# A change to a kernel

A Trainium2 kernel in Tile. Each change is traced through the code before it is run; then its result is given, and at the end why.

## The inputs

From the reference program:

~~~python
D_MODEL = 1024
BATCH = 1
SEQ = 256
DEPTH = 2
HEAD_DIM = 64
Q_BLOCK = 128
NSA_HEADS = 8
NSA_KV_HEADS = 2
CMP_LEN = 32
CMP_STRIDE = 16
CMP_HIDDEN = 256
SLC_LEN = 64
SLC_TOPN = 16
NSA_WINDOW = 512
FORCE_SCORE = 1e4
SB_HEADS = 4
SWA_HEADS = 4
SWA_KV_HEADS = 2
SWA_WINDOW = 128
NUM_BUCKETS = 32
MAX_DISTANCE = 128
N_BIAS_HEADS = NSA_HEADS + SWA_HEADS
D_FF = 2816
NORM_EPS = 1e-6
NEG_INF = -1e30
N_BRANCHES = 3
SPLIT_SIZES = (
    NSA_HEADS * HEAD_DIM,
    NSA_KV_HEADS * HEAD_DIM, NSA_KV_HEADS * HEAD_DIM,
    NSA_KV_HEADS * HEAD_DIM, NSA_KV_HEADS * HEAD_DIM,
    NSA_KV_HEADS * HEAD_DIM, NSA_KV_HEADS * HEAD_DIM,
    3 * NSA_HEADS,
    SB_HEADS * HEAD_DIM, SB_HEADS * HEAD_DIM, SB_HEADS * HEAD_DIM,
    SWA_HEADS * HEAD_DIM, SWA_KV_HEADS * HEAD_DIM, SWA_KV_HEADS * HEAD_DIM,
    N_BRANCHES * D_MODEL,
)
D_IN = sum(SPLIT_SIZES)
SPLIT_POINTS = tuple(int(p) for p in np.cumsum(SPLIT_SIZES)[:-1])
GRID_W = 64
CTX_LEN = 256
EPS = 1e-6
def setup_inputs(seed=0):
    out = dict(first_inputs(seed))
    for name, value in second_inputs(seed + 1).items():
        if name != "x":
            out[name + "_2"] = value
    return out
def setup_inputs(seed=0):
    import zlib
    import numpy as np
    out = dict(_drawn_inputs(seed))
    spreads = {}
    factors = {'ffn1_norm': 3.906,
     'mix_norm': 3.49,
     'nsa_q_norm': 8.0,
     'nsa_k_norm': 8.0,
     'swa_q_norm': 8.0,
     'swa_k_norm': 8.0,
     'swa_sinks': 62.592,
     'ffn2_norm': 4.733,
     'norm_mix_g_2': 4.305,
     'norm_mlp_g_2': 25.041,
     'hy_conv_b_2': 4.547,
     'attn_sink_2': 8.0,
     'final_g_2': 20.576,
     'ret_log_rate_2': 27.712,
     'od_w_in_2': 8.0,
     'od_w_out_2': 8.0}
    for name, (base, spread) in spreads.items():
        noise = np.random.default_rng([zlib.crc32(name.encode()), seed]).standard_normal(out[name].shape)
        drawn = base * np.exp(spread * noise) if base else spread * noise
        out[name] = jnp.asarray(drawn.astype(out[name].dtype))
    for name, factor in factors.items():
        out[name] = (out[name] * factor).astype(out[name].dtype)
    return out
~~~

## The kernel

This version passes the check below. Parts that the changes do not touch are left out, as marked.

~~~python
import math
from contextlib import ExitStack
import numpy as np
import concourse.bacc as bacc
import concourse.bass as bass
import concourse.tile as tile
from concourse import mybir
from concourse.bass_utils import run_bass_kernel_spmd
F32 = mybir.dt.float32
F32R = mybir.dt.float32r
AF = mybir.ActivationFunctionType
ALU = mybir.AluOpType
# ... lines 13 to 15 left out
D = 1024
S = 256
F1 = 2816
F2 = 4096
NEG = -1e30
EPS = 1e-6
L = 256
HALF = (slice(0, 64), slice(64, 128))
# ... lines 24 to 30 stand in the diff
FFN_MORE = dict(wraw=3, whi=1, wlo=1)
MIX_MORE = dict(whi=1, wlo=1)
def consts():
    c = {}
    p = np.arange(128)
    c["ident"] = np.eye(128, dtype=np.float32)
# ... lines 37 to 78 left out
    ang = ((np.float32(2.0 * math.pi) * tl).astype(np.float32) * bands[None, :]).astype(np.float32).astype(np.float64)
    c["hyz"] = np.ascontiguousarray(np.concatenate([tl, np.cos(ang), -np.sin(ang)], 1).astype(np.float32).T)
    c["hyt"] = np.ascontiguousarray(-tl.reshape(2, 128).T)
    return c
class Net:
    def __init__(self, ctx, nc, tc, a):
# ... lines 85 to 97 stand in the diff
        return t
    def load_const(self, name):
        src = self.a["c_" + name]
        t = self.const.tile(list(src.shape), F32, name="k_" + name)
        self.nc.gpsimd.dma_start(t, src)
        return t
    def setup(self):
# ... lines 105 to 111 stand in the diff
        nc.sync.dma_start(self.x[:, :, 0:512], xs[:, :, 0:512])
        self.ident = self.const.tile([128, 128], F32, name="k_ident")
        nc.scalar.dma_start(self.ident, a["c_ident"])
        v0 = self.act.tile([16, 128], F32, name="v0")
        nc.scalar.dma_start(v0, a["ffn1_norm"].rearrange("l (k d) -> (l k) d", d=128))
        nc.sync.dma_start(self.x[:, :, 512:1024], xs[:, :, 512:1024])
        ps = self.tp.tile([128, 16], F32, name="tp")
        nc.tensor.transpose(ps, v0, self.ident[:16, :16])
# ... lines 120 to 125 left out
    def setup_loads(self):
        nc, a = self.nc, self.a
        ld = nc.gpsimd.dma_start
        va = self.act.tile([128, 128], F32, name="junk", bufs=2)
# ... lines 130 to 146 left out
        vb = self.act.tile([128, 128], F32, name="junk", bufs=2)
# ... lines 148 to 160 left out
    def setup_rest(self):
        nc = self.nc
        va, vb = self.raw_rows
        ps = self.tp.tile([128, 2, 128], F32, name="tp")
        nc.tensor.transpose(ps[:, 0], va, self.ident)
        nc.tensor.transpose(ps[:, 1], vb, self.ident)
# ... lines 167 to 172 left out
    def background(self, steps, tiles=1, wait=0):
        self.fill, self.rate = steps, len(steps) / tiles
        self.credit = -wait * self.rate
    def tick(self):
        self.credit += self.rate
        while self.fill and self.credit >= 1.0:
            self.credit -= 1.0
            self.fill.pop(0)()
    def drain_fill(self):
        while self.fill:
            self.fill.pop(0)()
    def gain(self, name, l):
        if name == "ffn1_norm":
            return self.v0[:, 8 * l:8 * l + 8]
# ... lines 187 to 193 stand in the diff
        return pool.tile(shape, F32 if name == "wraw" else F32R, name=name, bufs=bufs)
    def more_weights(self, pool=None, **k):
        self.more_pool, self.more, self.turn = pool, k, {}
    def wload(self, src, k0, nk, c0, cn):
        nc = self.nc
        shape = [128, 2, 512] if cn > 256 else [128, 4, 256]
        raw = self.wtile("wraw", shape)
        hi = self.wtile("whi", shape)
        lo = self.wtile("wlo", shape)
        sl = (slice(None), slice(0, nk), slice(0, cn))
# ... lines 204 to 215 stand in the diff
        step = 2 if cn > 256 else 4
        return [(k0, min(step, nk - k0)) for k0 in range(0, nk, step)]
    def gemm(self, lhs, nk, src, c0, cn, nt, k_base=0, mid=None, done=None, skew=(False, False), turn=0):
        nc = self.nc
        out = [self.acc.tile([128, 512], F32, name="acc") for _ in range(nt)]
# ... lines 221 to 246 stand in the diff
                nc.tensor.matmul(o, h, wl, start=False, stop=False)
                nc.tensor.matmul(o, l, wh, start=False, stop=kt == end)
                if done and kt == end:
                    done(t, out[t])
            i += n
        return out
    def gemm_t(self, hT, nk, src, c0, cn, tok, skew=False, whole=False):
        nc = self.nc
        nt = tok.stop - tok.start
        per = 512 // nt
        banks = [self.acc.tile([128, per, nt], F32, name="acc") for _ in range(cn // 128 // per)]
        out = [banks[c // per][:, c % per] for c in range(cn // 128)]
# ... lines 259 to 265 stand in the diff
            part = []
            for k0, m in plan[i:i + n]:
                hi, lo = self.wload(src, k0, m, c0, cn)
                part += [(k0 + j, hi[:, j], lo[:, j]) for j in range(m)]
            last = i + n == len(plan)
# ... lines 271 to 277 stand in the diff
                order = [(k, c, slice(0, nt)) for k in part for c in cols]
            for (kt, wh, wl), c, q in order:
                cs = slice(c * 128, c * 128 + 128)
                ts = slice(tok.start + q.start, tok.start + q.stop)
                o = out[c][:, q]
                st, en = kt == 0 and q.start == 0 and c % per == 0, kt == nk - 1
                nc.tensor.matmul(o, wh[:, cs], xh[:, kt, ts], start=st, stop=False, skip_group_check=skew_or_pair)
                nc.tensor.matmul(o, wl[:, cs], xh[:, kt, ts], start=False, stop=False, skip_group_check=skew_or_pair)
                nc.tensor.matmul(o, wh[:, cs], xl[:, kt, ts], start=False, stop=en, skip_group_check=skew_or_pair)
            i += n
        return (out, banks) if whole else out
    def rstd(self, ss, n, inv_n, out=None):
        nc = self.nc
        ms = self.sm.tile([128, 32], F32, name="ms")
        nc.vector.tensor_scalar(ms[:, :n], ss, inv_n, EPS, op0=ALU.mult, op1=ALU.add)
        r = out if out is not None else self.sm.tile([128, 32], F32, name="rs")
        nc.gpsimd.tensor_tensor(r[:, :n], ms[:, :n], self.mhalf[:, :n], op=ALU.pow)
        return r
    def row_stats(self, x, ss, i, nt=2, c0=0, cn=512):
        nc = self.nc
        for t in range(nt):
            junk = self.act.tile([128, 512], F32, name="junk", bufs=2)
            nc.scalar.activation(junk[:, :cn], x[:, t, c0:c0 + cn], AF.Square, accum_out=ss[:, t, i:i + 1])
    def row_rstd(self, ss):
        nt = ss.shape[1]
        s2 = self.sm.tile([128, 4], F32, name="s2")
        self.nc.vector.tensor_reduce(s2[:, :nt], ss, axis=AX.X, op=ALU.add)
        return self.rstd(s2[:, :nt], nt, 1.0 / D)
    def split_T(self, x, h, w, hi, lo):
        nc = self.nc
        for kp in (2 * h, 2 * h + 1):
            ps = self.tp.tile([128, 2, 256], F32, name="tp")
            for j in range(2):
                for t in range(2):
                    kt = 2 * kp + j
                    nc.tensor.transpose(ps[:, j, t * 128:t * 128 + 128], x[:, t, kt * 128:kt * 128 + 128], self.ident)
            if w is None:
                ks = slice(2 * kp, 2 * kp + 2)
                nc.scalar.copy(hi[:, ks], ps)
                nc.vector.tensor_sub(lo[:, ks], ps, hi[:, ks].bitcast(F32))
                continue
            for j in range(2):
                kt = 2 * kp + j
                nc.scalar.activation(hi[:, kt], ps[:, j], AF.Copy, scale=w[:, kt:kt + 1])
                nc.vector.scalar_tensor_tensor(lo[:, kt], ps[:, j], w[:, kt:kt + 1], hi[:, kt].bitcast(F32),
                                               op0=ALU.mult, op1=ALU.subtract)
    def prep(self, x, w):
        h = self.hp.tile([128, 2, 8, 256], F32R, name="hA")
        hi, lo = h[:, 0], h[:, 1]
        ss = self.sm.tile([128, 2, 2], F32, name="ss")
        def piece(c0, cn):
            h = c0 // 512
            self.split_T(x, h, w, hi, lo)
            self.row_stats(x, ss, h, c0=h * 512)
        def finish():
# ... lines 333 to 371 stand in the diff
                f()
        return piece, finish
    def residual(self, x, lhs, nk, src, f, nxt=None, first=None):
        nc = self.nc
        for h in range(2):
            def done(t, acc):
                xs = x[:, t, h * 512:h * 512 + 512]
                nc.vector.scalar_tensor_tensor(xs, acc, f, xs, op0=ALU.mult, op1=ALU.add)
            self.gemm(lhs, nk, src, h * 512, 512, 2, done=done, mid=(lambda: nxt[0](0, 512)) if nxt and h == 1 else None if h else first)
        if nxt:
            nxt[0](512, 512)
    def ffn(self, x, pre, wg, wu, wd, nxt, hook):
        nc, tc = self.nc, self.tc
        lhs, r = pre[1]()
        with tc.tile_pool(name="ffn", bufs=2) as fp, tc.tile_pool(name="fa", bufs=1) as self.ffp:
# ... lines 387 to 389 left out
            def turn(c0, cn, t, av):
                nb = cn // 128
                ps = self.tp.tile([128, 4, 128], F32, name="tp")
                for b in range(nb):
                    nc.tensor.transpose(ps[:, b], av[:, b * 128:b * 128 + 128], self.ident)
                sl = (slice(None), slice(c0 // 128, c0 // 128 + nb), slice(t * 128, t * 128 + 128))
                nc.scalar.copy(ahi[sl], ps[:, :nb])
                nc.vector.tensor_sub(alo[sl], ps[:, :nb], ahi[sl].bitcast(F32))
            late = []
            def turn_late():
                while late:
                    turn(*late.pop(0))
            for c0 in range(0, F1, 512):
                cn = min(512, F1 - c0)
                g = self.gemm(lhs, 8, wg, c0, cn, 2, mid=turn_late)
                u = self.gemm(lhs, 8, wu, c0, cn, 2)
                for t in range(2):
                    sg = fp.tile([128, 512], F32, name="sg")
                    nc.scalar.activation(sg[:, :cn], g[t][:, :cn], AF.Silu, scale=r[:, t:t + 1])
# ... lines 409 to 411 left out
                    late.append((c0, cn, t, av))
# ... lines 413 to 420 left out
    def bias_strips(self):
# ... lines 422 to 424 left out
        with self.tc.tile_pool(name="bs", bufs=1) as bp:
# ... lines 426 to 429 left out
            rb = bp.tile([32, 12], F32, name="rb")
            nc.sync.dma_start(rb, a["rel_bias"])
            ps = self.tp.tile([128, 512], F32, name="tp")
            nc.tensor.matmul(ps[:12, :384], rb, oh, start=True, stop=True)
            row = bp.tile([12, 384], F32, name="brow")
# ... lines 435 to 443 left out
    def head_stats(self, mp, src, n, r):
        nc = self.nc
        ss = self.sm.tile([128, 2, 8], F32, name="hs")
        for t in range(2):
            sq = self.act.tile([128, 8, 64], F32, name="junk", bufs=2)
# ... lines 449 to 456 left out
        acc = self.gemm(lhs, 8, w, c0, cn, 2)
# ... lines 458 to 469 left out
            ps = self.tp.tile([128, 2, 256], F32, name="tp")
# ... lines 471 to 503 left out
        hi = self.hp.tile([128, 8, 512], F32R, name="hA")
        lo = self.hp.tile([128, 8, 512], F32R, name="hB")
# ... lines 506 to 508 left out
        A = self.act.tile([128, 2, 2, 128], F32, name="junk", bufs=2)
        ide = self.ident.rearrange("p (i two) -> p two i", two=2)
        for kv in range(2):
            ps = self.tp.tile([128, 2, 2, 64], F32, name="tp")
# ... lines 513 to 523 left out
        hp = self.tp.tile([128, 256], F32, name="tp")
# ... lines 525 to 527 left out
        def part(kv, q):
            raw = self.wtile("wraw", [128, 4, 256])
            w1 = a["nsa_cmp_%s_w1" % "kv"[kv]][l].rearrange("(j p) m -> p j m", p=128)
            nc.sync.dma_start(raw, w1[:, q * 4:q * 4 + 4])
            for jj in range(4):
                j = q * 4 + jj
                c = 32 * (2 * (j % 2) + kv)
                nc.tensor.matmul(hp[c:c + 32], B[:, j, kv].rearrange("p g n -> p (g n)"), raw[:, jj],
                                 start=j < 2, stop=j >= 14)
# ... lines 537 to 539 left out
            pt = self.tp.tile([128, 2, 2, 32], F32, name="tp")
# ... lines 541 to 546 left out
            po = self.tp.tile([32, 2, 64], F32, name="tp")
# ... lines 548 to 563 left out
            ps = self.tp.tile([128, 2, 16], F32, name="tp")
# ... lines 565 to 572 left out
            ps = self.tp.tile([128, 2, 128], F32, name="tp")
# ... lines 574 to 580 left out
    def put_split(self, hi, lo, src):
        self.nc.scalar.copy(hi, src)
        self.nc.vector.tensor_sub(lo, src, hi.bitcast(F32))
    def nsa(self, mp, t, g, qT, strip, sc, vs, vw, vc, gates, yhi, ylo):
        nc = self.nc
        nk = 128 * (t + 1)
        nb = t + 1
        tok = slice(t * 128, t * 128 + 128)
        S = mp.tile([128, 4, 2, nk], F32, name="big", bufs=4)
        if t == 0:
            ps = [self.tp.tile([128, 2, 2, 128], F32, name="tp") for _ in HALF]
# ... lines 592 to 600 left out
                ps = [self.tp.tile([128, 2, 256], F32, name="tp") for _ in HALF]
# ... lines 602 to 607 left out
        psc = self.tp.tile([128, 2, 32], F32, name="tp")
# ... lines 609 to 617 left out
        sm = self.sm.tile([128, 12], F32, name="sme")
# ... lines 619 to 637 left out
        per = 4 // (2 * nb)
        for h0 in range(0, 4, per):
            ps = self.tp.tile([128, per, 2 * nb, 128], F32, name="tp")
# ... lines 641 to 649 left out
        psc = self.tp.tile([32, 4, 128], F32, name="tp")
# ... lines 651 to 654 left out
        y = self.tp.tile([128, 2, 128], F32, name="tp")
# ... lines 656 to 667 left out
        pa = [self.tp.tile([128, 2, 256], F32, name="tp") for _ in HALF]
        pb = [self.tp.tile([128, 2, 128], F32, name="tp") for _ in HALF]
# ... lines 670 to 682 left out
        nc.scalar.activation(E, E, AF.Exp, scale=-1.0)
# ... lines 684 to 687 left out
            ps = self.tp.tile([128, 2, 256], F32, name="tp")
# ... lines 689 to 691 left out
        ps = self.tp.tile([128, 4, 128], F32, name="tp")
# ... lines 693 to 695 left out
        y = self.tp.tile([128, 2, 256], F32, name="tp")
# ... lines 697 to 706 left out
    def swa(self, mp, t, wqT, strip, wv, sink, yhi, ylo):
        nc = self.nc
        nb = t + 1
        nk = 128 * nb
        tok = slice(t * 128, t * 128 + 128)
        S = mp.tile([128, 4, nk], F32, name="big", bufs=4)
        ps = [self.tp.tile([128, 2, nk], F32, name="tp") for _ in HALF]
# ... lines 714 to 718 left out
        w = self.softmax_sink(S, [S[:, h] for h in range(4)], sink)
# ... lines 720 to 722 left out
        per = 4 // nb
        for h0 in range(0, 4, per):
            ps = self.tp.tile([128, per, nb, 128], F32, name="tp")
            for j in range(per):
                for kb in range(nb):
                    nc.tensor.transpose(ps[:, j, kb], S[:, h0 + j, kb * 128:kb * 128 + 128], self.ident)
            nc.scalar.copy(PT[:, :, h0:h0 + per].rearrange("p b h t -> p h b t"), ps)
        y = self.tp.tile([128, 2, 128], F32, name="tp")
# ... lines 731 to 735 left out
        self.put_split(yhi[:, 6:8, tok], ylo[:, 6:8, tok], y)
    def softmax_sink(self, S, rows, sink):
# ... lines 738 to 740 left out
        nc.vector.tensor_tensor(mx, mx, sink, op=ALU.max)
        nm = self.sm.tile([128, 4], F32, name="snm")
        nc.vector.tensor_scalar(nm, mx, -1.0, None, op0=ALU.mult)
        sm = self.sm.tile([128, 4], F32, name="ssm")
        for h, row in enumerate(rows):
            nc.scalar.activation(row, row, AF.Exp, bias=nm[:, h:h + 1], accum_out=sm[:, h:h + 1])
        es = self.sm.tile([128, 4], F32, name="ses")
        nc.vector.tensor_add(es, sink, nm)
# ... lines 749 to 753 left out
    def mixer(self, x, l, pre, nxt):
        nc, tc, a = self.nc, self.tc, self.a
        lhs, r = pre[1]()
        gain = lambda n: self.va[:, self.vrow[n] + l:self.vrow[n] + l + 1]
        w = a["w_in"][l]
# ... lines 759 to 765 stand in the diff
            kv1 = self.nat(mp, w, 512, 512, lhs, r, "kv1")
            kd = self.normed_k(mp, kv1[:, :, 256:384], "kd")
            self.key_tiles(kd, lambda g: self.KT[:, g, 0], gain("nsa_k_norm"))
            vc = []
            self.background(self.compress(mp, kv1, l, vc), 18)
            sqk = self.nat(mp, w, 1304, 512, lhs, r, "sqk")
            skT = mp.tile([128, 2, 256], F32, name="skT")
            for i in range(2):
                ps = self.tp.tile([128, 2, 256], F32, name="tp")
                for j in range(2):
                    for t in range(2):
                        nc.tensor.transpose(ps[:, j, t * 128:t * 128 + 128], sqk[:, t, i * 256 + j * 128:i * 256 + j * 128 + 128], self.ident)
                if i == 0:
                    nc.vector.tensor_copy(self.SQ, ps)
                else:
                    nc.scalar.activation(skT, ps, AF.Copy, scale=0.125)
# ... lines 782 to 788 left out
            for t in range(2):
                self.swa(mp, t, wqT, ws, wkv[:, :, 128:256], sink, yhi, ylo)
# ... lines 791 to 802 left out
            nc.scalar.activation(gates.rearrange("p t b h -> p t (b h)"), kv2[:, :, 256:280], AF.Tanh, scale=0.5)
# ... lines 804 to 810 left out
            def gate(b, h):
                acc = self.gemm(lhs, 8, w, 2584 + b * 1024 + h * 512, 512, 2)
# ... lines 813 to 819 left out
            def merge(b, h):
                src, k0, nk = ups[b]
                acc = self.gemm(lambda kt, t: (yhi[:, kt, t * 128:t * 128 + 128], ylo[:, kt, t * 128:t * 128 + 128]),
# ... lines 823 to 852 left out
        nc.scalar.activation(th, cv, AF.Tanh, scale=0.5)
# ... lines 854 to 858 left out
        for tok in range(2):
# ... lines 860 to 887 left out
            ps = self.tp.tile([128, 256], F32, name="tp")
# ... lines 889 to 901 left out
        raw = self.act.tile([96, 128], F32, name="modraw", bufs=1)
        bias = self.act.tile([128, 128], F32, name="junk", bufs=2)[:96]
# ... lines 904 to 909 left out
        ps = self.tp.tile([128, 96], F32, name="tp")
# ... lines 911 to 913 left out
        for kind, n in ((1, "norm_mix_g_2"), (4, "norm_mlp_g_2")):
# ... lines 915 to 923 left out
    def add_gated(self, xs, acc, gate):
        nc = self.nc
        tmp = self.act.tile([128, 512], F32, name="junk", bufs=2)[:, :acc.shape[1]]
        nc.vector.tensor_mul(tmp, acc, gate)
        nc.vector.tensor_add(xs, xs, tmp)
# ... lines 929 to 941 left out
    def hyena_filter(self):
# ... lines 943 to 945 left out
        with tc.tile_pool(name="hyf", bufs=1) as hp:
# ... lines 947 to 956 left out
                ps = self.tp.tile([64, 256], F32, name="tp")
# ... lines 958 to 970 left out
                    ps = self.tp.tile([128, 512], F32, name="tp")
# ... lines 972 to 979 left out
            ps = self.tp.tile([128, 4], F32, name="tp")
# ... lines 981 to 992 left out
            pr = self.tp.tile([1, 512], F32, name="tp")
# ... lines 994 to 1004 left out
                    ps = self.tp.tile([128, 512], F32, name="tp")
# ... lines 1006 to 1009 left out
    def even(self, x, ctx, hT, m, new_hT):
# ... lines 1011 to 1014 left out
        with tc.tile_pool(name="even", bufs=1) as ep:
# ... lines 1016 to 1033 left out
                t1 = self.act.tile([128, 8, 2, 16], F32, name="junk", bufs=2)[:, :nh]
                t2 = self.act.tile([128, 8, 2, 16], F32, name="junk", bufs=2)[:, :nh]
# ... lines 1036 to 1049 left out
                ps = self.tp.tile([128, 512], F32, name="tp")
# ... lines 1051 to 1055 left out
                ps = self.tp.tile([128, 512], F32, name="tp")
# ... lines 1057 to 1063 left out
                y = self.tp.tile([128, 4, 128], F32, name="tp")
# ... lines 1065 to 1068 left out
                    rows = [self.tp.tile([128, nk], F32, name="tp") for _ in HALF]
# ... lines 1070 to 1093 left out
                        ps = self.tp.tile([128, per, nb, 128], F32, name="tp")
# ... lines 1095 to 1129 left out
                ps = self.tp.tile([128, 512], F32, name="tp")
# ... lines 1131 to 1140 left out
            for s in range(2):
# ... lines 1142 to 1147 left out
                        ps = self.acc.tile([128, 512], F32, name="acc")
# ... lines 1149 to 1151 left out
                    t1 = self.act.tile([128, 512], F32, name="junk", bufs=2)
                    t2 = self.act.tile([128, 512], F32, name="junk", bufs=2)
# ... lines 1154 to 1159 left out
                for cp in range(2):
                    ps = self.tp.tile([128, 2, 256], F32, name="tp")
                    tmp = self.act.tile([128, 2, 256], F32, name="junk", bufs=2)
# ... lines 1163 to 1171 left out
                    sl = (slice(None), slice(2 * cp, 2 * cp + 2), slice(s * 256, s * 256 + 256))
                    self.put_split(yhi[sl], ylo[sl], tmp)
            gt = ep.tile([128, 2, D], F32, name="b8", bufs=5)
            ga = [self.mod_row(None, 0, tok, 2, gt[:, tok]) for tok in range(2)]
            ylhs = lambda kt, t: (yhi[:, kt, t * 128:t * 128 + 128], ylo[:, kt, t * 128:t * 128 + 128])
            pres = [self.prep_mod(ctx, m, 1, 3, self.b8T(ep)), self.prep_mod(x, m, 0, 3, self.b8T(ep))]
            return self.out_gated(x, ctx, ylhs, 8, a["ev_w_out_2"][0], ga, pres, new_hT, turn=4)
# ... lines 1179 to 1181 left out
    def out_gated(self, x, ctx, lhs, nk, src, rows, pres=None, new_hT=None, after=None, turn=0):
        nt = 4 if ctx is not None else 2
        hT = None
        end = SPLIT[nt] if pres or after else [512]
        for c0, cn in zip([0] + [1024 - sum(end[i:]) for i in range(len(end))], [512] + end):
            last = c0 + cn == D and pres
            if last:
                hT = new_hT()
            def mid():
                for p in pres:
                    p[0](0, 512)
            def done(t, acc):
                if nt == 2:
# ... lines 1195 to 1212 stand in the diff
        w1, w2 = a["mlp_w1_2"][i], a["mlp_w2_2"][i]
        nt = 4 if ctx is not None else 2
        ntok = 128 * nt
        toks = slice(0, 512) if ctx is not None else slice(256, 512)
        nchunk = 4
        with tc.tile_pool(name="mlp", bufs=1) as mp:
            if ctx is not None:
                self.ffp = mp
                def bufs():
                    t = [mp.tile([128, 2, 1024], F32, name="xA%d" % j) for j in range(2)]
# ... lines 1223 to 1233 stand in the diff
                    for i, acc in enumerate(banks):
                        c = slice(i * n, i * n + n)
                        rl = mp.tile([128, n, ntok], F32, name="rl", bufs=2)
                        nc.scalar.activation(rl, acc, AF.Relu)
# ... lines 1238 to 1244 stand in the diff
                pres = make_pres(mp) if last and make_pres else None
                hT2 = self.out_gated(x, ctx, lhs, nchunk * 4, w2[r0:r0 + nchunk * 512], rows, pres, new_hT, after if last else None)
        return hT2
    def odd(self, x, hT, m, new_hT):
        nc, tc, a = self.nc, self.tc, self.a
        w = a["od_w_in_2"][0]
        xh, xl = hT
        lhs = lambda kt, t: (xh[:, kt, t * 128:t * 128 + 128], xl[:, kt, t * 128:t * 128 + 128])
        lat = lambda kt, t: lhs(kt, t + 2)
        with tc.tile_pool(name="odd", bufs=1) as op:
            yhi = op.tile([128, 16, 256], F32R, name="yhi")
            ylo = op.tile([128, 16, 256], F32R, name="ylo")
# ... lines 1257 to 1263 stand in the diff
                Vh = op.tile([128, 4, 512], F32R, name="Vh")
                Vl = op.tile([128, 4, 512], F32R, name="Vl")
                acc = self.gemm(lhs, 8, w, 2048 + h * 512, 512, 4, skew=(h == 0, False))
                for t in range(4):
                    self.put_split(Vh[:, t], Vl[:, t], acc[t])
                return Vh, Vl
            def turned(bufs, pool_name, n, r, tok0, dst):
                cos, sin = tabs[:, 2 * r, tok0:tok0 + n], tabs[:, 2 * r + 1, tok0:tok0 + n]
                t1 = self.act.tile([128, 512], F32, name="junk", bufs=2)[:, :n]
                t2 = self.act.tile([128, 512], F32, name="junk", bufs=2)[:, :n]
# ... lines 1274 to 1279 left out
            for h in range(4):
                Vh, Vl = vproj(h)
                ka = self.gemm_t(hT, 8, w, 1024 + h * 256, 256, slice(0, 512))
                kr = []
                for r in range(2):
                    k = op.tile([128, 2, 512], F32, name="kr", bufs=2)
                    turned(ka, "k", 512, r, 0, k)
                    kr.append(k)
                qa = self.gemm_t(hT, 8, w, h * 256, 256, slice(256, 512))
                qr = []
                for r in range(2):
                    q = op.tile([128, 2, 256], F32, name="qr", bufs=2)
                    turned(qa, "q", 256, r, 256, q)
                    qr.append(q)
                sts = []
                for r in range(2):
                    st = op.tile([128, 512], F32, name="strip", bufs=2)
                    nc.scalar.activation(st, dexp[:, r], AF.Exp, scale=lg[:, r * 4 + h:r * 4 + h + 1])
# ... lines 1298 to 1300 left out
                    plan = ((0, 256, 0, 2), (1, 128, 0, 2), (2, 0, 0, 2), (3, 0, 1, 1)) if r == 0 else \
                           ((0, 128, 0, 2), (1, 0, 0, 2), (3, 256, 0, 2), (2, 384, 0, 1))
                    sh = op.tile([128, 4, 256], F32R, name="sh", bufs=2)
                    sl = op.tile([128, 4, 256], F32R, name="sl", bufs=2)
                    for pi in range(2):
                        ps = self.tp.tile([128, 2, 256], F32, name="tp")
                        for j in range(2):
                            kt, c0, t0, tn = plan[2 * pi + j]
# ... lines 1309 to 1311 left out
                            tmp = self.act.tile([128, 512], F32, name="junk", bufs=2)[:, :tn * 128]
                            nc.vector.tensor_mul(tmp, ps[:, j, :tn * 128], st[:, c0:c0 + tn * 128])
                            ts = slice(t0 * 128, (t0 + tn) * 128)
                            self.put_split(sh[:, kt, ts], sl[:, kt, ts], tmp)
                    sts.append((sh, sl, plan))
                ys = []
                for r in range(2):
                    g = self.gemm(lat, 8, w, 4096 + r * 2048 + h * 512, 512, 2)
                    sh, sl, plan = sts[r]
                    for t in range(2):
                        sg = op.tile([128, 512], F32, name="sg", bufs=4)
                        nc.scalar.activation(sg, g[t], AF.Tanh, scale=0.5)
                        nc.vector.scalar_tensor_tensor(sg, sg, 1.0, g[t], op0=ALU.add, op1=ALU.mult)
                        o = self.tp.tile([128, 512], F32, name="tp")
                        kts = [kt for kt, c0, t0, tn in plan if t0 <= t < t0 + tn]
                        for n, kt in enumerate(kts):
                            ts = slice(t * 128, t * 128 + 128)
                            nc.tensor.matmul(o, sh[:, kt, ts], Vh[:, kt], start=n == 0, stop=False)
                            nc.tensor.matmul(o, sh[:, kt, ts], Vl[:, kt], start=False, stop=False)
                            nc.tensor.matmul(o, sl[:, kt, ts], Vh[:, kt], start=False, stop=n == len(kts) - 1)
                        ss = self.sm.tile([128, 32], F32, name="oss")
                        junk = self.act.tile([128, 512], F32, name="junk", bufs=2)
                        nc.scalar.activation(junk, o, AF.Square, accum_out=ss[:, 0:1])
                        rr = self.rstd(ss[:, 0:1], 1, 1.0 / 512)
                        nc.vector.scalar_tensor_tensor(sg, o, rr[:, 0:1], sg, op0=ALU.mult, op1=ALU.mult)
                        ys.append(sg)
                for t in range(2):
                    y = ys[t]
                    nc.vector.tensor_add(y, y, ys[2 + t])
                    ps = self.tp.tile([128, 4, 128], F32, name="tp")
                    for b in range(4):
                        nc.tensor.transpose(ps[:, b], y[:, b * 128:b * 128 + 128], self.ident)
                    sl = (slice(None), slice(4 * h, 4 * h + 4), slice(t * 128, t * 128 + 128))
                    self.put_split(yhi[sl], ylo[sl], ps)
            gk = op.tile([128, D], F32, name="kr", bufs=2)
            ga = self.mod_row(None, 1, 0, 2, gk)
# ... lines 1348 to 1355 stand in the diff
        with tc.tile_pool(name="h2", bufs=1) as hp:
            ctx = hp.tile([128, 2, D], F32, name="ctx")
            nc.scalar.dma_start(ctx, a["ctx_2"].rearrange("b (t p) d -> p (b t) d", p=128))
            hT = self.even(x, ctx, hT, m0, new_hT)
            m1 = []
            def pres(pool):
                self.drain_fill()
                r = []
                for t, tok in ((ctx, 1), (x, 0)):
                    xA = pool.tile([128, 8, 256], F32, name="xA%d" % tok)
                    r.append(self.prep_mod(t, m1[0], tok, 0, xA))
                return r
            hT = self.mlp(x, ctx, hT, 0, pres, new_hT, m1=m1)
            hT = self.odd(x, hT, m1[0], new_hT)
            fg = self.load_to(hp, a["final_g_2"].rearrange("(o d) -> o d", o=1).to_broadcast([128, D]), [128, D], "ctx", eng=nc.gpsimd)
            ss = self.sm.tile([128, 2, 4], F32, name="fss", bufs=1)
            nc.vector.memset(ss, 0.0)
            o = out.rearrange("b (t p) d -> p (b t) d", p=128)
            y = self.hp.tile([128, 2, D], F32, name="hA")
            def after(t, c0, cn):
                self.row_stats(x[:, t:t + 1], ss[:, t:t + 1], c0 // 256, 1, c0, cn)
                c = slice(c0, c0 + cn)
                nc.vector.tensor_mul(y[:, t, c], x[:, t, c], fg[:, c])
                if c0 + cn == D:
                    r = self.row_rstd(ss[:, t:t + 1])
                    for j in range(2):
                        c = slice(j * 512, j * 512 + 512)
                        if not j:
                            (nc.vector if t else nc.gpsimd).tensor_scalar(y[:, t, c], y[:, t, c], r[:, 0:1], None, op0=ALU.mult)
                        else:
                            nc.scalar.activation(y[:, t, c], y[:, t, c], AF.Copy, scale=r[:, 0:1])
                        (nc.scalar if j else nc.sync).dma_start(o[:, t, c], y[:, t, c])
            self.mlp(x, None, hT, 1, after=after)
def body(nc, tc, a, out, stage=None):
    with ExitStack() as ctx:
        net = Net(ctx, nc, tc, a)
        x = net.x
        net.hp = ctx.enter_context(tc.tile_pool(name="hp", bufs=1))
        with tc.tile_pool(name="b1", bufs=1) as net.b1:
            pre = net.prep(x, net.gain("ffn1_norm", 0))
# ... lines 1396 to 1400 left out
            for l in range(2):
# ... lines 1402 to 1410 left out
                pre = net.ffn(x, pre, a["ffn1_w_gate"][l], a["ffn1_w_up"][l], a["ffn1_w_down"][l],
                              lambda: net.prep(x, net.gain("mix_norm", l)), hook1)
                pre = net.mixer(x, l, pre, lambda: net.prep(x, net.gain("ffn2_norm", l)))
                with tc.tile_pool(name="pre", bufs=1) as pp:
                    st = {}
                    def hook2(chunk):
                        if chunk:
                            return
                        if l == 0:
                            g = net.hyena_filter()
                            steps, ada = [lambda: next(g, None)] * HY, net.ada(0, range(2, 4), bufs)
                            for i, f in enumerate(ada):
                                steps.insert(W2 + 2 * i, f)
                            net.background(steps, T2)
                            return
                        c = pp.tile([128, 2, D], F32, name="ctx")
                        nc.scalar.dma_start(c, a["ctx_2"].rearrange("b (t p) d -> p (b t) d", p=128))
                        st["m0"] = net.mod_columns(0)
                        st["ctx"] = piece, finish = net.prep_mod(c, st["m0"], 1, 0, pp.tile([128, 8, 256], F32, name="xA1"))
                        net.background([lambda: piece(0, 512), lambda: piece(512, 512)] + net.ada(1, range(2), bufs), T3, W3)
                    def nxt():
                        if l == 0:
                            return net.prep(x, net.gain("ffn1_norm", 1))
                        st["hT"] = net.new_hT()
                        net.background(net.fill + st["ctx"][1](*st["hT"], 0, run=False), 8)
                        return net.prep_mod(x, st["m0"], 0, 0, pp.tile([128, 8, 256], F32, name="xA0"))
                    pre = net.ffn(x, pre, a["ffn2_w_gate"][l], a["ffn2_w_up"][l], a["ffn2_w_down"][l], nxt, hook2)
                    if l:
# ... lines 1439 to 1445 stand in the diff
        arrays["in_%s_dram" % name] = v
        args[name] = nc.dram_tensor("in_%s_dram" % name, v.shape, mybir.dt.from_np(v.dtype), kind="ExternalInput").ap()
    out = nc.dram_tensor("out_0_dram", (1, S, D), F32, kind="ExternalOutput").ap()
    with tile.TileContext(nc) as tc:
        body(nc, tc, args, out)
    r = run_bass_kernel_spmd(nc, [arrays], core_ids=[0])
    return r.results[0]["out_0_dram"]
~~~

## The check

Each version is built for the chip and then run in the instruction-level simulator with its race detector on. The run must end, and the outputs must be finite and agree with the reference within bounds. A version can fail by a data race, a semaphore race, a deadlock, NaN or inf, wrong values, a read of memory that it has not written, or a refusal by the build. The simulator fills memory that was never written with NaN and refuses most reads of bytes that still belong to an earlier tile. Tile gives a tile its slot at its first write; tiles of one tag take their slots in the order in which the code first writes them, while other ready work may be reordered; a deadlock over slots is found when the kernel is built.

## Change 1, to the kernel above

~~~diff
--- before.py
+++ after.py
@@ -24,7 +24,6 @@
 NAT = 5
 HY, W2 = 14, 4
 CB = 4
-ENG = {2: [0, 1], 4: [0, 1, 1]}
 T1, T2, T3, T4 = 46, 54, 28, 36
 W1, W3, W4 = 0, 4, 8
 SPLIT = {2: [512], 4: [512]}
@@ -85,13 +84,18 @@
         self.nc, self.tc, self.a, self.ctx = nc, tc, a, ctx
         pool = lambda n, b, **k: ctx.enter_context(tc.tile_pool(name=n, bufs=b, **k))
         self.const = pool("const", 1)
+        self.gap(pool, "gap0", 16)
         self.wp = pool("wp", 3)
         self.act = pool("act", 1)
         self.sm = pool("sm", 4)
+        self.gap(pool, "gap1", 56)
         self.acc = pool("acc", 4, space=PS)
         self.tp = pool("tp", 4, space=PS)
         self.dram = pool("dram", 1, space=DRAM)
         self.setup()
+    def gap(self, pool, name, n):
+        t = pool(name, 1).tile([128, n], F32, name=name)
+        self.nc.gpsimd.memset(t, 0.0)
     def load_to(self, pool, src, shape, name, eng=None, **k):
         t = pool.tile(shape, F32, name=name, **k)
         (eng or self.nc.sync).dma_start(t, src)
@@ -105,7 +109,6 @@
         nc, a = self.nc, self.a
         self.background([])
         self.loads = 0
-        self.eng = []
         self.more_weights()
         self.x = self.act.tile([128, 2, D], F32, name="x")
         xs = a["x"].rearrange("b (t p) d -> p (b t) d", p=128)
@@ -187,7 +190,7 @@
         r = self.vrow[name] + 8 * l
         return self.va[:, r:r + 8]
     def wtile(self, name, shape):
-        own = {"wraw": 4, "whi": 3, "wlo": 3}[name]
+        own = 4
         more = self.more.get(name, 0)
         i = self.turn[name] = (self.turn.get(name, -1) + 1) % (own + more)
         pool, bufs = (self.wp, own) if i < own else (self.more_pool, more)
@@ -204,12 +207,8 @@
         nc.sync.dma_start(raw[sl], src[k0 * 128:(k0 + nk) * 128, c0:c0 + cn].rearrange("(k p) n -> p k n", p=128))
         self.loads += 1
         with self.tc.high_priority(120 if self.loads <= 2 else 0):
-            e = self.eng.pop(0) if self.eng else 0
-            if e & 2:
-                nc.gpsimd.tensor_copy(hi[sl], raw[sl])
-            else:
-                nc.scalar.copy(hi[sl], raw[sl])
-            (nc.gpsimd if e & 1 else nc.vector).tensor_sub(lo[sl], raw[sl], hi[sl].bitcast(F32))
+            nc.scalar.copy(hi[sl], raw[sl])
+            nc.vector.tensor_sub(lo[sl], raw[sl], hi[sl].bitcast(F32))
         self.tick()
         return hi, lo
     def tiles(self, src, nk, c0, cn):
@@ -221,26 +220,27 @@
         plan = self.tiles(src, nk, c0, cn)
         plan = [p for p in plan if p[0] >= turn] + [p for p in plan if p[0] < turn]
         first, end = plan[0][0], sum(plan[-1]) - 1
-        group = 2 if cn > 256 else 1
-        i = 0
+        group = 4 if cn > 256 else 2
+        i = done_k = 0
         while i < len(plan):
-            if mid and i == min(2, len(plan) - 1):
-                mid()
             n = 1
-            if nt == 4 and i == 0 and skew[0] or skew[1] and i == len(plan) - group:
+            if i == 0 and skew[0] or skew[1] and i == len(plan) - group:
                 n = group
             part = []
             for k0, m in plan[i:i + n]:
                 hi, lo = self.wload(src, k0, m, c0, cn)
                 part += [(k0 + j, hi[:, j, :cn], lo[:, j, :cn]) for j in range(m)]
             last = i + n == len(plan)
-            if i == 0 and skew[0] and nt == 4:
-                order = [(k, t) for ts in ((0, 1), (2, 3)) for k in part for t in ts]
+            if i == 0 and skew[0]:
+                order = [(k, t) for ts in (((0, 1), (2, 3)) if nt == 4 else ((0,), (1,))) for k in part for t in ts]
             elif last:
                 order = [(k, t) for t in range(nt) for k in part]
             else:
                 order = [(k, t) for k in part for t in range(nt)]
             for (kt, wh, wl), t in order:
+                if mid and done_k == min(4, nk - 2) * nt:
+                    mid()
+                done_k += 1
                 h, l = lhs(kt + k_base, t)
                 o = out[t][:, :cn]
                 nc.tensor.matmul(o, h, wh, start=kt == first, stop=False)
@@ -259,7 +259,7 @@
         skew_or_pair = skew or per > 1
         xh, xl = hT
         plan = self.tiles(src, nk, c0, cn)
-        group = 2 if cn > 256 else 1
+        group = 4 if cn > 256 else 2
         i = 0
         while i < len(plan):
             n = group if i == 0 and skew else 1
@@ -271,7 +271,8 @@
             cols = range(cn // 128)
             if i == 0 and skew:
                 hf = nt // 2
-                order = [(k, c, slice(q * hf, q * hf + hf)) for q in range(2) for k in part for c in cols]
+                order = [(k, c, slice(q * hf, q * hf + hf)) for q in range(2)
+                         for ks in [part[j:j + 2] for j in range(0, len(part), 2)] for c in cols for k in ks]
             elif last:
                 order = [(k, c, slice(0, nt)) for c in cols for k in part]
             else:
@@ -333,39 +334,41 @@
             lhs = lambda kt, t: (hi[:, kt, t * 128:t * 128 + 128], lo[:, kt, t * 128:t * 128 + 128])
             return lhs, self.row_rstd(ss)
         return piece, finish
-    def prep_mod(self, x, m, tok, kind, xA):
-        nc = self.nc
-        ss = self.sm.tile([128, 2, 4], F32, name="ssm")
+    def prep_mod(self, x, m, tok, kind, xA, nt=2):
+        nc = self.nc
+        n = 128 * nt
+        ss = self.sm.tile([128, nt, 4], F32, name="ssm")
         seen = []
         def piece(c0, cn):
             k0 = c0 // 128
-            ps = [self.tp.tile([128, 2, 256], F32, name="tp") for _ in range(cn // 256)]
-            for t in range(2):
+            per = 4 // nt
+            ps = [self.tp.tile([128, per, n], F32, name="tp") for _ in range(cn // 128 // per)]
+            for t in range(nt):
                 for i in range(cn // 128):
-                    nc.tensor.transpose(ps[i // 2][:, i % 2, t * 128:t * 128 + 128], x[:, t, (k0 + i) * 128:(k0 + i) * 128 + 128], self.ident)
+                    nc.tensor.transpose(ps[i // per][:, i % per, t * 128:t * 128 + 128], x[:, t, (k0 + i) * 128:(k0 + i) * 128 + 128], self.ident)
             for i in range(cn // 128):
-                nc.scalar.activation(xA[:, k0 + i], ps[i // 2][:, i % 2], AF.Copy, scale=m[:, tok, kind + 1, k0 + i:k0 + i + 1])
-            self.row_stats(x, ss, len(seen), c0=c0, cn=cn)
+                nc.scalar.activation(xA[:, k0 + i], ps[i // per][:, i % per], AF.Copy, scale=m[:, tok, kind + 1, k0 + i:k0 + i + 1])
+            self.row_stats(x, ss, len(seen), nt, c0=c0, cn=cn)
             seen.append(c0)
-        rb = self.act.tile([128, 1, 256], F32, name="rb", bufs=2)
+        rb = self.act.tile([128, 1, n], F32, name="rb", bufs=2)
         def scales():
             r = self.row_rstd(ss[:, :, :len(seen)])
-            dg = self.act.tile([128, 2, 128], F32, name="junk", bufs=2)
-            ps = self.tp.tile([128, 2, 128], F32, name="tp")
-            for t in range(2):
+            dg = self.act.tile([128, nt, 128], F32, name="junk", bufs=2)
+            ps = self.tp.tile([128, nt, 128], F32, name="tp")
+            for t in range(nt):
                 nc.vector.tensor_scalar(dg[:, t], self.ident, r[:, t:t + 1], None, op0=ALU.mult)
                 nc.tensor.matmul(ps[:, t], self.ones, dg[:, t], start=True, stop=True)
             nc.scalar.copy(rb[:, 0], ps.rearrange("p t k -> p (t k)"))
         def part(hi, lo, cols, kp):
             ks = slice(2 * kp, 2 * kp + 2)
-            nc.vector.tensor_mul(xA[:, ks], xA[:, ks], rb.to_broadcast([128, 2, 256]))
+            nc.vector.tensor_mul(xA[:, ks], xA[:, ks], rb.to_broadcast([128, 2, n]))
             for kt in (2 * kp, 2 * kp + 1):
                 sh = m[:, tok, kind, kt:kt + 1]
                 nc.scalar.activation(hi[:, kt, cols], xA[:, kt], AF.Identity, bias=sh)
                 nc.vector.scalar_tensor_tensor(lo[:, kt, cols], xA[:, kt], sh, hi[:, kt, cols].bitcast(F32),
                                                op0=ALU.add, op1=ALU.subtract)
         def finish(hi, lo, col0, run=True):
-            steps = [scales] + [lambda kp=kp: part(hi, lo, slice(col0, col0 + 256), kp) for kp in range(4)]
+            steps = [scales] + [lambda kp=kp: part(hi, lo, slice(col0, col0 + n), kp) for kp in range(4)]
             if not run:
                 return steps
             for f in steps:
@@ -759,7 +762,7 @@
         with tc.tile_pool(name="mix", bufs=1) as mp:
             self.more_weights(mp, **MIX_MORE)
             M = self.mixer_tiles()
-            sink = mp.tile([128, 4], F32, name="sink")
+            sink = mp.tile([128, 64], F32, name="sink")[:, 0:4]
             nc.sync.dma_start(sink, a["swa_sinks"][l:l + 1].to_broadcast([128, 4]))
             yhi = mp.tile([128, 8, 256], F32R, name="yhi")
             ylo = mp.tile([128, 8, 256], F32R, name="ylo")
@@ -1195,18 +1198,17 @@
                     xs, row = x[:, t], rows[0]
                 else:
                     xs, row = (ctx[:, t], rows[1]) if t < 2 else (x[:, t - 2], rows[0])
-                self.add_gated(xs[:, c0:c0 + cn], acc[:, :cn], row[:, c0:c0 + cn])
+                with self.tc.high_priority(400 if last else 0):
+                    self.add_gated(xs[:, c0:c0 + cn], acc[:, :cn], row[:, c0:c0 + cn])
                 if after:
                     after(t, c0, cn)
-                if pres and c0 and t % 2:
-                    p = pres[t // 2]
+                if pres and c0 and (nt == 2 or t % 2):
+                    p = pres[t if nt == 2 else t // 2]
                     p[0](c0, cn)
                     if last:
-                        p[1](*hT, 256 if nt == 2 else 256 * (t // 2))
+                        p[1](*hT, 256 + 128 * t if nt == 2 else 256 * (t // 2))
             self.gemm(lhs, nk, src, c0, cn, nt, mid=mid if c0 == 512 and pres else None, done=done,
                       skew=(False, bool(last or after and c0)), turn=0 if c0 else turn)
-        if pres:
-            self.eng = list(ENG[nt])
         return hT
     def mlp(self, x, ctx, hT, i, make_pres=None, new_hT=None, after=None, m1=None):
         nc, tc, a = self.nc, self.tc, self.a
@@ -1223,11 +1225,30 @@
                     return [t[j // 2][:, j % 2] for j in range(4)]
                 self.background(self.ada(1, range(2, 6), bufs) + [lambda: None, lambda: m1.append(self.mod_columns(1))], T4, W4)
             rows = [self.mod_row(mp, i, tok, 5, "gm%d" % tok) for tok in range(2 if ctx is not None else 1)]
+            turns = []
             for part in range(F2 // 512 // nchunk):
                 parts = []
                 for ch in range(nchunk):
                     hi = mp.tile([128, 4, ntok], F32R, name="ahi", bufs=nchunk)
                     lo = mp.tile([128, 4, ntok], F32R, name="alo", bufs=nchunk)
+                    parts.append((hi, lo))
+                    if ctx is None and part == 0 and ch == 0:
+                        xlhs = lambda kt, t: tuple(h[:, kt, 256 + t * 128:384 + t * 128] for h in hT)
+                        acc = self.gemm(xlhs, 8, w1, 0, 512, nt, skew=(True, False))
+                        for t in range(nt):
+                            sq = mp.tile([128, 2, 256], F32, name="sq", bufs=2)
+                            rl = mp.tile([128, 2, 256], F32, name="rl", bufs=2)
+                            flat = lambda v: v.rearrange("p a n -> p (a n)")
+                            nc.scalar.activation(flat(rl), acc[t], AF.Relu)
+                            nc.vector.tensor_mul(sq, rl, rl)
+                            def turn(t=t, sq=sq, hi=hi, lo=lo):
+                                ps = self.tp.tile([128, 4, 128], F32, name="tp")
+                                for c in range(4):
+                                    nc.tensor.transpose(ps[:, c], sq[:, c // 2, c % 2 * 128:c % 2 * 128 + 128], self.ident)
+                                ts = slice(t * 128, t * 128 + 128)
+                                self.put_split(hi[:, :, ts], lo[:, :, ts], ps)
+                            turns.append(turn)
+                        continue
                     banks = self.gemm_t(hT, 8, w1, (part * nchunk + ch) * 512, 512, toks,
                                         skew=ctx is not None and part == 0 and ch == 0, whole=True)[1]
                     n = 4 // len(banks)
@@ -1238,7 +1259,8 @@
                         sq = mp.tile([128, n, ntok], F32, name="sq", bufs=2)
                         nc.vector.tensor_mul(sq, rl, rl)
                         self.put_split(hi[:, c], lo[:, c], sq)
-                    parts.append((hi, lo))
+                    while turns:
+                        turns.pop(0)()
                 lhs = lambda kt, t: tuple(p[:, kt % 4, t * 128:t * 128 + 128] for p in parts[kt // 4])
                 r0 = part * nchunk * 512
                 last = part == F2 // 512 // nchunk - 1
@@ -1257,7 +1279,8 @@
             tabs = self.load_to(op, a["c_rope1"], [128, 4, 512], "rope1")
             dexp = self.load_to(op, a["c_decay"], [128, 2, 512], "dexp")
             dmask = self.load_to(op, a["c_dmask"], [128, 2, 128], "dmaskc")
-            lg = self.load_to(op, a["ret_log_rate_2"].rearrange("l r h -> l (r h)").to_broadcast([128, 8]), [128, 8], "lg")
+            lg = op.tile([128, 64], F32, name="lg")[:, 0:8]
+            nc.sync.dma_start(lg, a["ret_log_rate_2"].rearrange("l r h -> l (r h)").to_broadcast([128, 8]))
             nc.scalar.activation(lg, lg, AF.Exp)
             nc.vector.tensor_scalar(lg, lg, -1.0, None, op0=ALU.mult)
             def vproj(h):
@@ -1348,8 +1371,8 @@
             nc.vector.tensor_scalar(ga, ga, 0.5, None, op0=ALU.mult)
             ylhs = lambda kt, t: (yhi[:, kt, t * 128:t * 128 + 128], ylo[:, kt, t * 128:t * 128 + 128])
             xA = op.tile([128, 8, 256], F32, name="Vh")
-            pre = self.prep_mod(x, m, 0, 3, xA)
-            return self.out_gated(x, None, ylhs, 16, a["od_w_out_2"][0], [ga], [pre], new_hT)
+            pres = [self.prep_mod(x[:, t:t + 1], m, 0, 3, xA[:, :, t * 128:t * 128 + 128], 1) for t in range(2)]
+            return self.out_gated(x, None, ylhs, 16, a["od_w_out_2"][0], [ga], pres, new_hT)
     def second(self, x, hT, m0, out):
         nc, tc, a = self.nc, self.tc, self.a
         new_hT = self.new_hT
@@ -1439,7 +1462,7 @@
                         pre[1](*st["hT"], 256)
         net.second(x, st["hT"], st["m0"], out)
 def kernel(**inputs):
-    nc = bacc.Bacc("TRN2", target_bir_lowering=False, num_devices=1)
+    nc = bacc.Bacc("TRN2", target_bir_lowering=False, num_devices=1, dynamic_dma_scratch_size=8192)
     arrays, args = {}, {}
     for name, v in list(inputs.items()) + [("c_" + n, v) for n, v in consts().items()]:
         v = np.ascontiguousarray(v)
~~~

### Trace

1. The hunks, in order.
- `ENG` and `self.eng` are removed; the weight split runs only on ScalarE and VectorE.
- `gap0` and `gap1`: two new SBUF pools, each with one memset tile of 16 or 56 fp32 columns.
- `wtile`: `own` is 4 for all three tags; `whi` and `wlo` in `wp` go from 3 to 4 slots.
- `gemm`: `group` goes 2→4 (wide) and 1→2 (narrow); skew is allowed for nt=2; `mid()` moves inside the matmul loop, counted by `done_k`.
- `gemm_t`: `group` changes likewise, with a new skew order; touches `acc` banks.
- `prep_mod`: new `nt`; changes shapes of `ssm`, `rb`, `junk`, `tp` tiles.
- `sink` and `lg` become slices of [128, 64] tiles.
- `out_gated`: priority on `add_gated`; one `pres` entry per token tile for nt=2.
- `mlp`: a new first chunk when `ctx is None`, with deferred `turns`; tags `sq`, `rl`, `ahi`, `alo`, `tp`, `acc`.
- `odd`: two `prep_mod` objects on halves of `xA`.
- `dynamic_dma_scratch_size=8192`.

2. Space. Each weight tile is [128, 2, 512] or [128, 4, 256] of 4 bytes, 4096 B per partition. Two more slots add 8192 B. The Trainium skill, "SBUF — State Buffer", gives the descriptor scratch as 16 KiB per partition, so 8192 returns 8192 B. The gaps add 64 + 224 = 288 B, `sink` adds at most 240 B and `lg` at most 224 B. Net growth is under 800 B. The pool totals cannot be formed, since many tiles are left out. The same scratch holds the GpSimd descriptor rings; whether the GpSimd loads fit in half of it, the Trainium skill does not say. Both points stay open.

3. Weight slots under `group = 4`. Can four loaded tiles be live before the first matmul? `wload` takes one `wraw`, one `whi`, one `wlo` per plan entry. `whi` and `wlo` now have at least four slots, and `i` modulo `own + more` spreads loads over distinct slots. The four earlier tiles are read only by instructions written earlier in the code, so they are released. `raw` is freed by `tensor_sub`. Four slots cover four loads, with no cycle.

4. `gemm` plan arithmetic. For cn=512, step is 2.
- nk=8, `skew[0]`: the plan has 4 entries; i=0, n=4, `last` is true, and all kt 0..7 are in `part`. `start=kt == first` fires at kt 0 and `stop` at kt 7 for each t, on its own `acc` bank.
- nk=8, `skew[1]` (even, c0=512, turn=0): `i == len(plan) - group` is 0, n=4, order is t-major.
- nk=16, `skew[1]`: 8 entries; i=0..3 single, i=4 takes entries 4..7, and i becomes 8.
`done` fires at `kt == end` once per t in every case.

5. `mid` timing. It fires when `done_k == min(4, nk - 2) * nt`, once, because `done_k` is incremented straight afterwards.
- FFN, nk=8, nt=2: threshold 8, the start of plan entry 2, as before but after that `wload`.
- Even, c0=512, nt=4: threshold 16 in t-major order, that is after `done(0)` and `done(1)`. `done(1)` runs `pres[0][0](512, 512)` and then `p[1](*hT, 0)`, the finish, before `mid` has run `p[0](0, 512)`.

Is that so? Order is `[(k, t) for t in range(nt) for k in part]`, with 8 k per t. t=0 uses `done_k` 0..7 and t=1 uses 8..15. `done(1)` is called at the end of the item with `done_k` 15→16. `mid()` is checked at the top of the next item, the first of t=2. So `done(1)` does precede `mid`.

6. The nk of that call. `even` ends with `self.out_gated(x, ctx, ylhs, 8, a["ev_w_out_2"][0], ga, pres, new_hT, turn=4)`, so nk=8 and nt=4. `end = SPLIT[4] = [512]`, giving (c0, cn) = (0, 512), (512, 512). In the second call `last` is truthy, so `skew=(False, True)`, and `mid` is passed since `c0 == 512 and pres`. `tiles` gives (0,2), (2,2), (4,2), (6,2); `len(plan) - group` = 0. Before the change, group 2 made this 2, and `mid` ran at i=2 ahead of every `done`. After it, the whole gemm is one group.

7. Following `done(1)` in that call. `pres and c0 and (nt == 2 or t % 2)` holds; `p = pres[0]`, the `prep_mod` of `ctx`.
- `piece(512, 512)`: k0=4, writes `xA[:, 4..7]`, and `row_stats` writes `ss[:, t, 0]`; `seen` has length 1.
- `finish`: `scales` reduces `ss[:, :, :1]`, which is written, but holds only half of the sum of squares. The result is finite and wrong.
- `part` with kp=0: `nc.vector.tensor_mul(xA[:, ks], xA[:, ks], rb...)` reads `xA[:, 0:2]`. The only writer of those columns is `piece(0, 512)`, called from `mid`, which comes later in the code.

`xA` is `self.b8T(ep)`. Its body is left out; the neighbouring `gt` uses tag `b8` with `bufs=5` in the same pool. The first write under this name covers only kt 4..7, so kt 0..3 hold either an earlier tile's bytes or unwritten memory. `even` has long been using its pool at that point, which favours an earlier tile's bytes. Tile adds no write dependency for that read, and the later activation in `mid` is ordered after it. The read is certain on every schedule.

For `pres[1]`, `mid` runs before `done(3)`, so the `x` side is complete.

8. Other `out_gated` calls. In `mlp` with ctx, nk=16, nt=4: threshold 16 is reached after entries 0 and 1 (8 items each), before any `done`. In `odd`, nk=16, nt=2: threshold 8 falls after two entries, also early. Those orders hold.

9. `gemm_t` skew, nt=512, per=1, four banks. `part` has kt 0..7. `st` fires at kt 0, q=0 per bank. The Trainium skill, "PSUM — Partial Sum Buffer", says the first-matmul flag clears the bits of the whole bank, so the q=1 half finds clear bits at kt 0, overwrites, then accumulates. No second start hits the bank, and the sums come out right.

10. `prep_mod` with nt=1: per=4, one [128, 4, 128] PSUM tile of 2048 B, one bank. Two `rb` tiles share `bufs=2`. Columns are 256 + 128t, matching `xlhs`.

11. New `mlp` chunk. `sq` has two slots, held by t=0 and t=1 until `turns` run. In ch=1 the bank loop allocates further `sq` tiles before `while turns`. Their first write needs a slot whose readers are the deferred transposes. Those need `tp` and TensorE, and `put_split` on ScalarE and VectorE. Since ready work may be reordered, the transposes depend only on the first `sq` and can be issued earlier, so the slots free up. `hi` of ch=0 is first written in `turn`, after ch=1's `hi` in code order, while tiles of one tag are first written in code order. Then ch=1's `put_split` needs the new `sq`, which needs only the transposes, not `put_split` in `turn`. The transposes need two `tp` slots of four, and `tp` order among later tiles is unaffected. The chain transposes → new `sq` → ch=1 `ahi` → ch=0 `ahi` has no cycle.

12. Weighing. A build refusal for space (step 2) is possible but unshown, and the scratch size looks matched to the growth. A slot deadlock in step 11 was traced and not found. The fault of steps 5 to 7 is certain: in `even`, `part` reads `xA[:, 0:4]` before `piece(0, 512)` writes it. If the slot held an earlier tile, the simulator refuses the read; if fresh, the bytes hold NaN. Either way it is a read of unwritten bytes, met before any output compare. The forecast is failure by that read.

Verdict before the run: it reads memory that it has not written, or goes out of bounds (chance of passing: 4 in 100).

### Result

The version read memory that it had not written, or went out of bounds.

~~~text
RuntimeError: Attempt to read data for sbuf tensor b8_12294 (id: 1858) accessed memory that's potentially conflicting with
  - b8_11877 (line 1019, 
~~~

## Trying a fix

Steps 5 to 7 found this. The refused read, b8_12294, fits `xA` of the ctx `prep_mod` in `even`: `part` reads its columns 0 to 3 before `mid` writes them. The conflicting bytes belong to the earlier tile b8_11877, of line 1019, after which the message is cut. `mid` must precede every `done`, whatever the order of the items.

~~~diff
--- before.py
+++ after.py
@@ -223,4 +223,5 @@
         group = 4 if cn > 256 else 2
         i = done_k = 0
+        mid_k = min(4, nk - 2) * (1 if any(skew) and len(plan) == group else nt)
         while i < len(plan):
             n = 1
@@ -239,5 +240,5 @@
                 order = [(k, t) for k in part for t in range(nt)]
             for (kt, wh, wl), t in order:
-                if mid and done_k == min(4, nk - 2) * nt:
+                if mid and done_k == mid_k:
                     mid()
                 done_k += 1
~~~

In `even` the threshold becomes 4, inside the eight items of t=0, so both `piece(0, 512)` calls precede `done(0)`, and `ss` holds both halves when `scales` runs. Elsewhere with a `mid` the plan is longer than the group or unskewed, and the threshold stays. The order of first writes to `b8` returns to that of the passing version. Space passed the build's allocation; the new `mlp` chunk, with its deferred `sq` readers, and the halved scratch could still hide a second fault. Chance of passing: 82 in 100.

The patched version passed the check.

The run confirms that firing `mid` inside t=0 ends the refused read and that the outputs agree; the patched version was not run on a chip. The patch cures the fault and keeps `group = 4`. "`mid` must precede every `done`" is too strong for this call: with nt=4, `done(0)` runs no piece, since `t % 2` is 0, so ahead of `done(1)` would do. With nt=2, as in `odd`, `done(0)` runs a piece and a finish, and `mid` must come before it. The order of first writes to the `b8` tiles did not have to return: the failing version also wrote the `ctx` tile `xA` before the `x` one; what changed is which columns of the `ctx` tile were written before its finish. The slot of `xA` rests on `b8T`, which is left out.

## Why change 1 failed

The rule, from the check, is that most reads of bytes still belonging to an earlier tile are refused. The message names no instruction, so the reader is likely the `tensor_mul` of `part`.

In the passing kernel `if mid and i == min(2, len(plan) - 1)` ran `mid` before the last group, ahead of every `done`.

A chip would be harmed too (not run): the code order alone puts stale `xA` columns and an rstd from half the squares into the `ctx` half of `hT`.

The trace in hindsight. The forecast was right. Steps 5 to 7 decided it. One detail is false and changes nothing: step 5's "plan entry 2" holds only for the 512-wide FFN chunks; the last chunk has cn=256 and two entries of four k, so 8 is the start of entry 1, where `mid` also ran before.

Step 7 rested on the left-out `b8T` and guessed the tag from `gt`; the message names a `b8` tile and an earlier tile's bytes, not NaN, which fits that guess. Step 2 could not form the space total.

The run reached the simulator, so the build accepted the space and found no slot deadlock (steps 2, 3, 11). The half-sum rstd of step 7 shares the cause and is gone in the patched version. That version keeps the 8192 scratch, which settles the simulator only; the chip is not run.

To carry over. When a callback's trigger is moved to a matmul count, or a grouping change alters the loop order, list for every caller's nk, nt and skew where that callback falls relative to the other callbacks. Check that every slice a callback reads has its writer earlier in the code.
